# Feed-forward up-projection and convolution: two-matmul product for one operand half, conv and SiLU results held in paired 512-wide tiles, scratch slots rebalanced

A Trainium2 kernel in Tile, reviewed for correctness before it was run.

## The reference

~~~python
import jax, jax.numpy as jnp
from jax import lax
import numpy as np
D_MODEL = 1024
BATCH = 1
SEQ = 256
DEPTH = 2
HEAD_DIM = 64
SWA_Q_HEADS = 8
SWA_KV_HEADS = 2
SWA_WINDOW = 128
SB_HEADS = 8
SB_Q_BLOCK = 128
MOBA_HEADS = 8
MOBA_BLOCK = 256
MOBA_TOPK = 3
MOBA_Q_CHUNK = 16
BRANCH_WIDTH = 512
N_BRANCHES = 3
D_FF = 2816
CONV_WIDTH = 3
ROPE_THETA = 10000.0
RMS_EPS = 1e-6
IN_SIZES = (
    SWA_Q_HEADS * HEAD_DIM, SWA_KV_HEADS * HEAD_DIM, SWA_KV_HEADS * HEAD_DIM,
    SB_HEADS * HEAD_DIM, SB_HEADS * HEAD_DIM, SB_HEADS * HEAD_DIM,
    MOBA_HEADS * HEAD_DIM, MOBA_HEADS * HEAD_DIM, MOBA_HEADS * HEAD_DIM,
    N_BRANCHES * D_MODEL,
)
D_IN = sum(IN_SIZES)
kernel_name = "hybrid_gated_swa_stickbreak_moba_block"
def rmsnorm(x, g):
    xf = x.astype(jnp.float32)
    y = xf * lax.rsqrt(jnp.mean(xf * xf, axis=-1, keepdims=True) + RMS_EPS)
    return (y * g.astype(jnp.float32)).astype(x.dtype)
def rope_tables(seq):
    inv = ROPE_THETA ** (-jnp.arange(0, HEAD_DIM, 2, dtype=jnp.float32) / HEAD_DIM)
    ang = jnp.arange(seq, dtype=jnp.float32)[:, None] * inv[None, :]
    return jnp.cos(ang), jnp.sin(ang)
def apply_rope(x, cos, sin):
    x1, x2 = jnp.split(x.astype(jnp.float32), 2, axis=-1)
    c = cos[None, :, None, :]
    s = sin[None, :, None, :]
    return jnp.concatenate([x1 * c - x2 * s, x2 * c + x1 * s], axis=-1).astype(x.dtype)
def swa_sink_attention(q, k, v, sinks):
    B, S = q.shape[0], q.shape[1]
    W = SWA_WINDOW
    nblk = S // W
    G = SWA_Q_HEADS // SWA_KV_HEADS
    scale = HEAD_DIM ** -0.5
    qb = q.reshape(B, nblk, W, SWA_KV_HEADS, G, HEAD_DIM)
    kb = k.reshape(B, nblk, W, SWA_KV_HEADS, HEAD_DIM)
    vb = v.reshape(B, nblk, W, SWA_KV_HEADS, HEAD_DIM)
    pad = ((0, 0), (1, 0), (0, 0), (0, 0), (0, 0))
    kk = jnp.concatenate([jnp.pad(kb, pad)[:, :-1], kb], axis=2)
    vv = jnp.concatenate([jnp.pad(vb, pad)[:, :-1], vb], axis=2)
    scores = jnp.einsum('bnqhgd,bnkhd->bnhgqk', qb, kk).astype(jnp.float32) * scale
    qpos = jnp.arange(W)[:, None] + W
    kpos = jnp.arange(2 * W)[None, :]
    diff = qpos - kpos
    band = (diff >= 0) & (diff < W)
    blk = jnp.arange(nblk)[:, None, None]
    valid = band[None] & ((blk * W + kpos[None] - W) >= 0)
    scores = jnp.where(valid[None, :, None, None], scores, -jnp.inf)
    sink = sinks.astype(jnp.float32).reshape(SWA_KV_HEADS, G)[None, None, :, :, None, None]
    sink = jnp.broadcast_to(sink, scores.shape[:-1] + (1,))
    probs = jax.nn.softmax(jnp.concatenate([scores, sink], axis=-1), axis=-1)[..., :-1]
    out = jnp.einsum('bnhgqk,bnkhd->bnqhgd', probs.astype(v.dtype), vv)
    return out.reshape(B, S, SWA_Q_HEADS * HEAD_DIM)
def stick_breaking_attention(q, k, v):
    B, S, H, dh = q.shape
    nblk = S // SB_Q_BLOCK
    scale = dh ** -0.5
    q_blocks = q.reshape(B, nblk, SB_Q_BLOCK, H, dh).transpose(1, 0, 2, 3, 4)
    kpos = jnp.arange(S)
    def block(args):
        q_blk, i = args
        z = jnp.einsum('bqhd,bkhd->bhqk', q_blk, k).astype(jnp.float32) * scale
        qpos = i * SB_Q_BLOCK + jnp.arange(SB_Q_BLOCK)
        past = kpos[None, :] < qpos[:, None]
        log_beta = jax.nn.log_sigmoid(z)
        log_one_minus = jnp.where(past, jax.nn.log_sigmoid(-z), 0.0)
        remain = lax.cumsum(log_one_minus, axis=3, reverse=True) - log_one_minus
        w = jnp.where(past, jnp.exp(log_beta + remain), 0.0)
        return jnp.einsum('bhqk,bkhd->bqhd', w.astype(v.dtype), v)
    out = lax.map(block, (q_blocks, jnp.arange(nblk)))
    return out.transpose(1, 0, 2, 3, 4).reshape(B, S, H * dh)
def moba_attention(q, k, v):
    B, S, H, dh = q.shape
    nb = -(-S // MOBA_BLOCK)
    pad = nb * MOBA_BLOCK - S
    ksel = min(MOBA_TOPK, nb)
    scale = dh ** -0.5
    kp = jnp.pad(k, ((0, 0), (0, pad), (0, 0), (0, 0)))
    vp = jnp.pad(v, ((0, 0), (0, pad), (0, 0), (0, 0)))
    kb = kp.reshape(B, nb, MOBA_BLOCK, H, dh)
    vb = vp.reshape(B, nb, MOBA_BLOCK, H, dh)
    k_mean = jnp.mean(kb.astype(jnp.float32), axis=2)
    gate = jnp.einsum('bshd,bnhd->bhsn', q.astype(jnp.float32), k_mean)
    q_blk = jnp.arange(S) // MOBA_BLOCK
    past_blk = jnp.arange(nb)[None, :] < q_blk[:, None]
    gate = jnp.where(past_blk[None, None], gate, -jnp.inf)
    _, sel = lax.top_k(gate, ksel)
    sel_valid = sel < q_blk[None, None, :, None]
    C = MOBA_Q_CHUNK
    nchunk = S // C
    q_c = q.reshape(B, nchunk, C, H, dh).transpose(1, 0, 2, 3, 4)
    sel_c = sel.reshape(B, H, nchunk, C, ksel).transpose(2, 0, 1, 3, 4)
    valid_c = sel_valid.reshape(B, H, nchunk, C, ksel).transpose(2, 0, 1, 3, 4)
    kb_h = kb.transpose(0, 3, 1, 2, 4)
    vb_h = vb.transpose(0, 3, 1, 2, 4)
    gather = jax.vmap(jax.vmap(lambda blocks, idx: blocks[idx]))
    def chunk(args):
        q_blk, sel_blk, valid_blk, i = args
        t0 = i * C
        qpos = t0 + jnp.arange(C)
        own_start = (t0 // MOBA_BLOCK) * MOBA_BLOCK
        k_own = lax.dynamic_slice_in_dim(kp, own_start, MOBA_BLOCK, axis=1)
        v_own = lax.dynamic_slice_in_dim(vp, own_start, MOBA_BLOCK, axis=1)
        k_sel = gather(kb_h, sel_blk)
        v_sel = gather(vb_h, sel_blk)
        s_sel = jnp.einsum('bqhd,bhqnkd->bhqnk', q_blk, k_sel).astype(jnp.float32) * scale
        s_sel = jnp.where(valid_blk[..., None], s_sel, -jnp.inf).reshape(B, H, C, ksel * MOBA_BLOCK)
        s_own = jnp.einsum('bqhd,bkhd->bhqk', q_blk, k_own).astype(jnp.float32) * scale
        kpos_own = own_start + jnp.arange(MOBA_BLOCK)
        s_own = jnp.where(kpos_own[None, :] <= qpos[:, None], s_own, -jnp.inf)
        p = jax.nn.softmax(jnp.concatenate([s_sel, s_own], axis=-1), axis=-1)
        p_sel = p[..., :ksel * MOBA_BLOCK].reshape(B, H, C, ksel, MOBA_BLOCK).astype(v.dtype)
        p_own = p[..., ksel * MOBA_BLOCK:].astype(v.dtype)
        return (jnp.einsum('bhqnk,bhqnkd->bqhd', p_sel, v_sel)
                + jnp.einsum('bhqk,bkhd->bqhd', p_own, v_own))
    out = lax.map(chunk, (q_c, sel_c, valid_c, jnp.arange(nchunk)))
    return out.transpose(1, 0, 2, 3, 4).reshape(B, S, H * dh)
def causal_depthwise_conv(u, w, b):
    S = u.shape[1]
    up = jnp.pad(u, ((0, 0), (CONV_WIDTH - 1, 0), (0, 0)))
    out = b
    for tap in range(CONV_WIDTH):
        out = out + w[tap] * up[:, tap:tap + S]
    return out
def hybrid_layer(x, cos, sin, norm_mix, w_in, b_gate, sinks, w_branch, w_out,
                 norm_ffn, w_up, conv_w, conv_b, w_down):
    B, S, _ = x.shape
    h = rmsnorm(x, norm_mix)
    proj = h @ w_in
    points = np.cumsum(IN_SIZES)[:-1].tolist()
    qa, ka, va, qb, kb, vb, qc, kc, vc, gates = jnp.split(proj, points, axis=-1)
    heads = lambda t, n: t.reshape(B, S, n, HEAD_DIM)
    o_a = swa_sink_attention(apply_rope(heads(qa, SWA_Q_HEADS), cos, sin),
                             apply_rope(heads(ka, SWA_KV_HEADS), cos, sin),
                             heads(va, SWA_KV_HEADS), sinks)
    o_b = stick_breaking_attention(heads(qb, SB_HEADS), heads(kb, SB_HEADS), heads(vb, SB_HEADS))
    o_c = moba_attention(apply_rope(heads(qc, MOBA_HEADS), cos, sin),
                         apply_rope(heads(kc, MOBA_HEADS), cos, sin),
                         heads(vc, MOBA_HEADS))
    g = jax.nn.sigmoid(gates.reshape(B, S, N_BRANCHES, D_MODEL) + b_gate.reshape(N_BRANCHES, D_MODEL))
    merged = (g[:, :, 0] * (o_a @ w_branch[0])
              + g[:, :, 1] * (o_b @ w_branch[1])
              + g[:, :, 2] * (o_c @ w_branch[2]))
    x = x + merged @ w_out
    h = rmsnorm(x, norm_ffn)
    u = causal_depthwise_conv(h @ w_up, conv_w, conv_b)
    u_a, u_v = jnp.split(u, 2, axis=-1)
    return x + (jax.nn.silu(u_a) * u_v) @ w_down
def setup_inputs(seed: int = 0) -> dict:
    key = jax.random.key(seed)
    ks = jax.random.split(key, 13)
    f32 = jnp.float32
    nrm = lambda k, shape, s: jax.random.normal(k, shape, f32) * s
    return {
        "x": nrm(ks[0], (BATCH, SEQ, D_MODEL), 1.0),
        "norm_mix": 1.0 + nrm(ks[1], (DEPTH, D_MODEL), 0.02),
        "w_in": nrm(ks[2], (DEPTH, D_MODEL, D_IN), D_MODEL ** -0.5),
        "b_gate": nrm(ks[3], (DEPTH, N_BRANCHES * D_MODEL), 0.1),
        "sinks": nrm(ks[4], (DEPTH, SWA_Q_HEADS), 0.5),
        "w_branch": nrm(ks[5], (DEPTH, N_BRANCHES, BRANCH_WIDTH, D_MODEL), BRANCH_WIDTH ** -0.5),
        "w_out": nrm(ks[6], (DEPTH, D_MODEL, D_MODEL), D_MODEL ** -0.5),
        "norm_ffn": 1.0 + nrm(ks[7], (DEPTH, D_MODEL), 0.02),
        "w_up": nrm(ks[8], (DEPTH, D_MODEL, 2 * D_FF), D_MODEL ** -0.5),
        "conv_w": nrm(ks[9], (DEPTH, CONV_WIDTH, 2 * D_FF), CONV_WIDTH ** -0.5),
        "conv_b": nrm(ks[10], (DEPTH, 2 * D_FF), 0.01),
        "w_down": nrm(ks[11], (DEPTH, D_FF, D_MODEL), D_FF ** -0.5),
        "norm_final": 1.0 + nrm(ks[12], (D_MODEL,), 0.02),
    }
def reference(x, norm_mix, w_in, b_gate, sinks, w_branch, w_out, norm_ffn,
              w_up, conv_w, conv_b, w_down, norm_final):
    cos, sin = rope_tables(x.shape[1])
    for layer in range(DEPTH):
        x = hybrid_layer(x, cos, sin, norm_mix[layer], w_in[layer], b_gate[layer],
                         sinks[layer], w_branch[layer], w_out[layer], norm_ffn[layer],
                         w_up[layer], conv_w[layer], conv_b[layer], w_down[layer])
    return rmsnorm(x, norm_final)
_drawn_inputs = setup_inputs
def setup_inputs(seed=0):
    import zlib
    import numpy as np
    out = dict(_drawn_inputs(seed))
    spreads = {}
    factors = {'norm_mix': 3.702, 'sinks': 6.339, 'norm_ffn': 2.819, 'conv_b': 5.614, 'norm_final': 2.893}
    for name, (base, spread) in spreads.items():
        noise = np.random.default_rng([zlib.crc32(name.encode()), seed]).standard_normal(out[name].shape)
        drawn = base * np.exp(spread * noise) if base else spread * noise
        out[name] = __import__('jax').numpy.asarray(drawn.astype(out[name].dtype))
    for name, factor in factors.items():
        out[name] = (out[name] * factor).astype(out[name].dtype)
    return out
~~~

## The kernel before

This version passed the check below.

~~~python
from contextlib import ExitStack, nullcontext
import numpy as np
import concourse.bass as bass
import concourse.tile as tile
from concourse import mybir
from concourse._compat import with_exitstack
F32 = mybir.dt.float32
F32R = mybir.dt.float32r
BF = mybir.dt.bfloat16
AF = mybir.ActivationFunctionType
OP = mybir.AluOpType
AX = mybir.AxisListType
DEPTH = 2
D = 1024
S = 256
KT = 8
FF = 2816
NF = FF // 128
EPS = 1e-6
NEG = -1e30
CB = {"cq": 2304, "ck": 2816, "cv": 3328, "bq": 768, "bk": 1280, "bv": 1792, "aq": 0, "akv": 512}
BRANCHES = (1, 2, 0)
N_PIECE = 2 * 5 + 4 + 1 + 12 + 6 + 4 + 22 + 11
NORM = (5.0, 3.8, 1.4, 2.4)
ROT = (8.0, 4.0)
STICK = (4.0, 8.0, 2.0, 3.0, 10.0)
SOFT = (5.0, 3.0, 1.6, 1.5)
WARM = 10
def _halves(n):
    return np.concatenate([np.arange(0, n, 2), np.arange(1, n, 2)])
def _a(w, c, n=512):
    w, c = w[:, c : c + n][:, _halves(n)], 0
    return [w[512 * i : 512 * i + 512, c : c + n].reshape(4, 128, n).transpose(1, 0, 2).reshape(128, 4 * n) for i in range(2)]
def _b(w, c):
    return w[:, c : c + 256].reshape(8, 128, 2, 128).transpose(1, 2, 0, 3).reshape(128, 2048)
def _pack(w_in, w_branch, w_out, w_up, w_down):
    out = np.empty((DEPTH, N_PIECE, 128, 2048), np.float32)
    order = [0, 4, 1, 5, 2, 6, 3, 7]
    for l in range(DEPTH):
        wi = np.asarray(w_in[l])
        ps = []
        ps += _a(wi, CB["bv"])
        for n in ("bq", "bk"):
            ps += [_b(wi, CB[n]), _b(wi, CB[n] + 256)]
        for n in ("cq", "ck", "cv"):
            ps += _a(wi, CB[n])
        aq = wi[:, :512].reshape(D, 8, 64)[:, order].reshape(D, 512)
        ps += _a(aq, 0)
        p0, p1 = _a(wi, CB["akv"], 256)
        ps.append(np.concatenate([p0, p1], axis=1))
        for h in range(2):
            for i in BRANCHES:
                for c in range(2):
                    ps.append(_b(wi, 3840 + i * D + h * 512 + c * 256))
                wb = np.asarray(w_branch[l, i])[:, h * 512 : h * 512 + 512]
                if i == 0:
                    wb = wb.reshape(8, 64, 512)[order].reshape(512, 512)
                ps.append(wb.reshape(4, 128, 4, 128).transpose(1, 2, 0, 3).reshape(128, 2048))
        for i in range(4):
            ps.append(_b(np.asarray(w_out[l]), 256 * i))
        wu = np.asarray(w_up[l])
        for i in range(11):
            ps += [_b(wu, 256 * i), _b(wu, FF + 256 * i)]
        wd = np.asarray(w_down[l])
        if l < DEPTH - 1:
            wd = wd.reshape(NF, 128, KT, 128).transpose(1, 2, 0, 3).reshape(128, KT * NF * 128)
        else:
            wd = wd.reshape(NF * 128, 2, 512)[:, :, _halves(512)]
            wd = wd.reshape(NF, 128, D).transpose(1, 0, 2).reshape(128, NF * D)
        for i in range(11):
            ps.append(wd[:, 2048 * i : 2048 * i + 2048])
        assert len(ps) == N_PIECE
        for i, p in enumerate(ps):
            out[l, i] = p
    return out
def _constants():
    inv = np.float32(10000.0) ** (-np.arange(0, 64, 2, dtype=np.float32) / np.float32(64))
    ang = np.arange(S, dtype=np.float32)[:, None] * inv[None, :].astype(np.float32)
    c, s = np.cos(ang).astype(np.float32), np.sin(ang).astype(np.float32)
    cc, ss = np.concatenate([c, c], 1), np.concatenate([-s, s], 1)
    rope = np.stack([cc * np.float32(0.125), ss * np.float32(0.125), cc, ss], 1)
    rope = rope.reshape(2, 128, 4, 64).transpose(1, 0, 2, 3).reshape(128, 512).astype(np.float32)
    i = np.arange(128)
    causal = np.where(i[None, :] <= i[:, None], 0.0, NEG)
    window = np.where(i[None, :] > i[:, None], 0.0, NEG)
    strict_t = np.where(i[:, None] < i[None, :], 0.0, NEG)
    zero = np.zeros((128, 128))
    masks = np.concatenate([strict_t, zero, causal, window, causal], 1).astype(np.float32)
    fc = np.concatenate([np.eye(128), -(i[:, None] >= i[None, :]).astype(np.float32), -np.ones((128, 128))], 1).astype(np.float32)
    return rope, masks, fc
@with_exitstack
def trunk(ctx: ExitStack, tc: tile.TileContext, x, wpack, vecs, sinks, gain_out, rope, masks, fc, out):
    nc = tc.nc
    cp = ctx.enter_context(tc.tile_pool(name="cp", bufs=1))
    rawp = ctx.enter_context(tc.tile_pool(name="rawp", bufs=4))
    wp = ctx.enter_context(tc.tile_pool(name="wp", bufs=6))
    xp = ctx.enter_context(tc.tile_pool(name="xp", bufs=1))
    np_ = ctx.enter_context(tc.tile_pool(name="np", bufs=1))
    bp = ctx.enter_context(tc.tile_pool(name="bp", bufs=14))
    tp = ctx.enter_context(tc.tile_pool(name="tp", bufs=2))
    sp_ = ctx.enter_context(tc.tile_pool(name="sp", bufs=2))
    pm = ctx.enter_context(tc.tile_pool(name="pm", bufs=4, space=bass.MemoryType.PSUM))
    pa = ctx.enter_context(tc.tile_pool(name="pa", bufs=4, space=bass.MemoryType.PSUM))
    f3 = lambda a, n=S: a.rearrange("p (k n) -> p k n", n=n)
    def mm(n=512):
        t = pm.tile([128, 512], F32, name="mm", tag="mm")
        return t
    def at():
        return pa.tile([128, 512], F32, name="at", tag="at")
    def blk(dt=F32):
        return bp.tile([128, 1024], dt, name="blk", tag="blk")
    def blk2():
        return blk(F32R).rearrange("p (k h j i) -> p k h j i", k=2, h=2, j=2)
    def parts(mov, k):
        return mov[k // 2][:, k % 2] if isinstance(mov, list) else mov[:, k]
    def turns(v):
        return (v if len(v.shape) == 3 else v.rearrange("p (h i) -> p h i", h=2)).rearrange("p h i -> p i h")
    def unturn(v):
        return v.rearrange("p (i h) -> p h i", h=2) if len(v.shape) == 2 else v.rearrange("p a (i h) -> p a h i", h=2)
    def halves(v):
        return v.rearrange("p (h i) -> p h i", h=2) if len(v.shape) == 2 else v.rearrange("p a (h i) -> p a h i", h=2)
    def half(n=512):
        t = tp.tile([128, 512], F32, name="half", tag="half", bufs=5)
        return t[:, :n]
    def quarter():
        return tp.tile([128, S], F32, name="quarter", tag="quarter", bufs=8)
    clock, tasks, held = [0.0], [], [0]
    def matmul(out, lhsT, rhs, **kw):
        n = 1
        for k in rhs.shape[1:]:
            n *= k
        clock[0] += n / 2400 * (4 if lhsT.dtype == F32 else 1)
        return nc.tensor.matmul(out, lhsT, rhs, **kw)
    def transpose(out, in_):
        clock[0] += 0.11
        nc.tensor.transpose(out, in_, ident)
    def spawn(gen):
        tasks.append([0.0, gen])
        return tasks[-1]
    def resume(task):
        try:
            task[0] = next(task[1]) + clock[0]
        except StopIteration as e:
            tasks.remove(task)
            task[1] = None
    def tick():
        for task in list(tasks):
            if clock[0] >= task[0]:
                resume(task)
                break
    def finish(*ts):
        for task in ts:
            while task[1] is not None:
                resume(task)
    nc.scalar.preload_act_table_set("natural_log_exp_and_others")
    NG = 2 * DEPTH * KT
    gx = xp.tile([128, NG + KT * S], F32, name="gx")
    xT = gx[:, NG:].rearrange("p (k n) -> p k n", k=KT)
    first = [rawp.tile([128, 2048], F32, name="raw", tag="raw") for _ in range(2)]
    for q, a, b in ((nc.scalar, 0, 1), (nc.scalar, 1, 2), (nc.gpsimd, 2, 4), (nc.gpsimd, 4, 6), (nc.gpsimd, 6, 8)):
        c = slice(NG + a * S if a else 0, NG + b * S)
        q.dma_start(gx[:, c], x[:, c])
    for i, a, b in ((0, 0, 1), (0, 1, 2), (0, 2, 4), (1, 0, 2), (1, 2, 4)):
        c = slice(a * 512, b * 512)
        nc.sync.dma_start(first[i][:, c], wpack[0, i, :, c])
    still = cp.tile([128, 512], BF, name="still")
    nc.vector.memset(still, 0.0)
    idle = at()
    for i in range(WARM):
        nc.tensor.matmul(idle, still[:, :128], still, start=True, stop=True)
    fct = cp.tile([128, 384], F32, name="fct")
    nc.sync.dma_start(fct, fc)
    ident = fct[:, 0:128]
    vec = cp.tile([128, DEPTH * 200], F32, name="vec")
    mkt = cp.tile([128, 5, 128], F32, name="mkt")
    rot = cp.tile([128, 2, 4, 64], F32, name="rot")
    sk = cp.tile([128, DEPTH * 8], F32, name="sk")
    def late_constants():
        nc.sync.dma_start(mkt, masks.rearrange("p (m n) -> p m n", m=5))
        nc.sync.dma_start(rot, rope.rearrange("p (t k d) -> p t k d", t=2, k=4))
        nc.sync.dma_start(vec, vecs)
        nc.sync.dma_start(sk, bass.AP(tensor=sinks.tensor, offset=sinks.offset, ap=[[0, 128], [1, DEPTH * 8]]))
    mhalf = cp.tile([128, 1], F32, name="mhalf")
    nc.vector.memset(mhalf, -0.5)
    ones = cp.tile([128, 1], F32, name="ones")
    nc.vector.memset(ones, 1.0)
    nU = cp.tile([128, 256], F32R, name="nU")
    power = sp_.tile([128, 2], F32, name="rn", tag="rn")
    nc.gpsimd.memset(power, 1.0)
    nc.gpsimd.tensor_tensor(power, power, mhalf.to_broadcast([128, 2]), OP.pow)
    def col(l, j):
        return vec[:, l * 200 + j : l * 200 + j + 1]
    def gain(i, k):
        return gx[:, i * KT + k : i * KT + k + 1]
    def new_cut():
        return [wp.tile([128, 1024], F32R, name=n, tag=n) for n in ("whi", "wlo")]
    def weights(l, i, n=1024):
        r = rawp.tile([128, 2048], F32, name="raw", tag="raw")
        nc.sync.dma_start(r, wpack[l, i])
        w = [new_cut() for _ in range(2)]
        for a in range(0, 2048, n):
            hi, lo = (q[:, a % 1024 : a % 1024 + n] for q in w[a // 1024])
            split(hi, lo, r[:, a : a + n])
        return lambda a, n: [q[:, a % 1024 : a % 1024 + n] for q in w[a // 1024]]
    def split(hi, lo, src):
        a = nc.scalar.activation(hi, src, AF.Copy)
        return a, nc.vector.tensor_tensor(lo, src, hi.bitcast(F32), OP.subtract)
    def grow(st, gi, k, ps, squares=True):
        xk = xT[:, k, :]
        if ps is not None:
            for c in range(0, ps.shape[-1], S):
                nc.vector.tensor_tensor(halves(xk), unturn(ps[:, c : c + S]), halves(xk), OP.add)
        if k == 0:
            st["h"] = np_.tile([128, KT, 2, 2, 128], F32R, name="xg", tag="xg")
        hi, lo = (st["h"][:, k, :, j, :] for j in range(2))
        xk = (halves, unturn)[gi % 2](xk)
        a = nc.scalar.activation(hi, xk, AF.Copy, scale=gain(gi, k))
        b = nc.vector.scalar_tensor_tensor(lo, xk, gain(gi, k), hi.bitcast(F32), op0=OP.mult, op1=OP.subtract)
        if squares:
            square(st, k)
        return a, b
    def square(st, k):
        if k == 0:
            st["sum"] = np_.tile([128, S], F32, name="ssum", tag="ssum")
            nc.scalar.activation(st["sum"], xT[:, k, :], AF.Square)
        else:
            sq = quarter()
            nc.scalar.activation(sq, xT[:, k, :], AF.Square)
            nc.vector.tensor_tensor(st["sum"], st["sum"], sq, OP.add)
    def scales(st):
        p = at()
        for t in range(2):
            nc.tensor.matmul(p[:, t : t + 1], st["sum"][:, t * 128 : t * 128 + 128], ones, start=True, stop=True,
                             skip_group_check=True)
        v = sp_.tile([128, 2], F32, name="var", tag="var")
        nc.vector.tensor_scalar(v, p[:, 0:2], 1.0 / D, EPS, op0=OP.mult, op1=OP.add)
        rn = sp_.tile([128, 2], F32, name="rn", tag="rn")
        nc.gpsimd.tensor_tensor(rn, v, mhalf.to_broadcast([128, 2]), OP.pow)
        return rn
    def spread(rn):
        p = at()
        for t in range(2):
            nc.tensor.matmul(p[:, t * 128 : t * 128 + 128], rn[:, t : t + 1].to_broadcast([128, 128]), ident, start=True,
                             stop=True, skip_group_check=True)
        rb = np_.tile([128, S], F32, name="rb", tag="rb")
        nc.vector.tensor_copy(rb, p[:, :S])
        return rb
    def norm_scales(st, wait, gap=NORM[2]):
        yield wait
        st["col"] = scales(st)
        yield gap
        st["row"] = spread(st["col"])
    def scaled(gi, rb):
        h = np_.tile([128, KT, 2, 2, 128], F32R, name="hs", tag="hs")
        order = (halves, unturn)[gi % 2]
        rp = order(rb)
        for c in range(4):
            n = half().rearrange("p (k h i) -> p k h i", k=2, h=2)
            d = slice(2 * c, 2 * c + 2)
            if c == 3:
                nc.gpsimd.tensor_tensor(n, order(xT[:, d, :]), rp.unsqueeze(1).to_broadcast([128, 2, 2, 128]), OP.mult)
                for k in range(2 * c, 2 * c + 2):
                    hi, lo = (h[:, k, :, j, :] for j in range(2))
                    nc.scalar.activation(hi, n[:, k % 2], AF.Copy, scale=gain(gi, k))
                    nc.vector.scalar_tensor_tensor(lo, n[:, k % 2], gain(gi, k), hi.bitcast(F32), op0=OP.mult, op1=OP.subtract)
                continue
            for k in range(2):
                nc.vector.scalar_tensor_tensor(n[:, k], order(xT[:, 2 * c + k, :]), gain(gi, 2 * c + k), rp, op0=OP.mult, op1=OP.mult)
            split(h[:, d, :, 0, :], h[:, d, :, 1, :], n)
        return h
    def three(ps, lh, ll, rh, rl, first, last):
        ps, rh, rl = ps.rearrange("p (i h) -> p i h", h=2), turns(rh), turns(rl)
        matmul(ps, lh, rh, start=first, stop=False)
        matmul(ps, lh, rl, start=False, stop=False)
        matmul(ps, ll, rh, start=False, stop=last)
        tick()
    def two(ps, lh, ll, v, first, last):
        both = v.rearrange("p h j i -> p (j i) h")
        matmul(f3(ps, 2), lh, both, start=first, stop=False)
        matmul(f3(ps[:, :S], 2), ll, turns(v[:, :, 0, :]), start=False, stop=last)
        tick()
    def product(ps, lh, ll, v, first, last):
        if ps.shape[-1] == 2 * S:
            two(ps, lh, ll, v, first, last)
        else:
            three(ps, lh, ll, v[:, :, 0, :], v[:, :, 1, :], first, last)
    def gemm_a(l, i, act, n=512):
        ws = [weights(l, i)] + ([weights(l, i + 1)] if n == 512 else [])
        per = 2048 // n
        ps = [mm(), mm()]
        for t, k in [(t, k) for k in range(8) for t in range(2)]:
            wh, wl = ws[k // per](k % per * n, n)
            three(ps[t][:, :n], act[:, k, t, 0, :], act[:, k, t, 1, :], wh, wl, k == 0, k == 7)
        return ps
    def gemm_b(w, f, mov, ps, nk=8, ks=None):
        for k in ks or range(nk):
            product(ps, *w((f * nk + k) * 128, 128), parts(mov, k), k == 0, k == nk - 1)
    def rotary(dst, ps, t, nh, kind):
        v = ps.rearrange("p (h d) -> p h d", d=64)
        a, b = dst, half(nh * 64)
        av, bv = (q.rearrange("p (h d) -> p h d", d=64) for q in (a, b))
        co = rot[:, t, kind : kind + 1, :].to_broadcast([128, nh, 64])
        nc.vector.tensor_tensor(av, v, co, OP.mult)
        for s in range(2):
            si = rot[:, t, kind + 1 : kind + 2, s * 32 : s * 32 + 32].to_broadcast([128, nh, 32])
            nc.vector.tensor_tensor(bv[:, :, s * 32 : s * 32 + 32], v[:, :, 32 - s * 32 : 64 - s * 32], si, OP.mult)
        nc.vector.tensor_tensor(dst, a, b, OP.add)
    def rotated(dst, ps, nh, kind):
        n = nh // 2
        gs = [half(nh * 64) for _ in range(2)]
        for t, g in enumerate(gs):
            rotary(g, ps[t][:, : nh * 64], t, nh, kind)
        yield ROT[0]
        for t, g in enumerate(gs):
            while held[0] > 3:
                yield 1.0
            p = at()
            for j in range(n):
                transpose(p[:, j * 128 : j * 128 + 128], g[:, j * 128 : j * 128 + 128])
            full, hi, lo = dst
            p = f3(p[:, : n * 128], 128)
            if t == 0:
                nc.vector.tensor_copy(full, p)
            if kind or t:
                c = slice(t * 128, t * 128 + 128) if kind else slice(0, 128)
                split(hi[:, :, c], lo[:, :, c], p)
            yield ROT[1]
    def head_rows(r):
        return slice(r * 64, r * 64 + 64)
    def attend(o_, wt, v, vcol):
        os_ = [at() for _ in range(2)]
        for b, o in enumerate(os_):
            for pp in range(2):
                p = 2 * b + pp
                for w, kt, q, st, en in ((0, 0, 0, True, True), (1, 0, 1, True, False), (2, 1, 1, False, True)):
                    for r in range(2):
                        c = slice(r * 512 + p * 128, r * 512 + p * 128 + 128)
                        matmul(o[head_rows(r), pp * 256 + q * 128 : pp * 256 + q * 128 + 128], v[:, kt, vcol(p, r) : vcol(p, r) + 64],
                               wt[w][:, c], start=st, stop=en, skip_group_check=True)
        for b, o in enumerate(os_):
            split(o_[b][:, :, :, 0, :], o_[b][:, :, :, 1, :], halves(f3(o)))
        yield 1.0
    def attend_shared(o_, wt, v):
        os_ = [at() for _ in range(2)]
        for b, o in enumerate(os_):
            for w, kt, q, st, en in ((0, 0, 0, True, True), (1, 0, 1, True, False), (2, 1, 1, False, True)):
                for r in range(2):
                    c = r * 512 + b * 256
                    matmul(f3(o)[head_rows(r), :, q * 128 : q * 128 + 128], v[:, kt, r * 64 : r * 64 + 64],
                           f3(wt[w][:, c : c + 256], 128), start=st, stop=en, skip_group_check=True)
        for b, o in enumerate(os_):
            split(o_[b][:, :, :, 0, :], o_[b][:, :, :, 1, :], halves(f3(o)))
        yield 1.0
    def stick(o_, qT, kT, v):
        wt = [blk() for _ in range(3)]
        z, sp = {}, {}
        def logits(j, kt, q):
            z[j] = [at() for _ in range(2)]
            held[0] += 2
            for p in range(4):
                for r in range(2):
                    matmul(z[j][r][:, p * 128 : p * 128 + 128], kT[head_rows(r), p, kt * 128 : kt * 128 + 128],
                           qT[head_rows(r), p, q * 128 : q * 128 + 128], start=p == 0, stop=False, skip_group_check=True)
            sp[j] = []
            for zz in z[j]:
                if kt == q:
                    zv = zz.rearrange("p (h q) -> p h q", h=4)
                    nc.vector.tensor_tensor(zv, zv, mkt[:, 0:1, :].to_broadcast([128, 4, 128]), OP.add)
                e = half()
                nc.scalar.activation(e, zz, AF.Abs)
                nc.scalar.activation(e, e, AF.Exp, scale=-1.0)
                nc.scalar.activation(e, e, AF.Ln, bias=1.0)
                s = half()
                nc.vector.scalar_tensor_tensor(s, zz, 0.0, e, op0=OP.max, op1=OP.add)
                ab = blk(F32R)
                split(halves(ab[:, :512]), halves(ab[:, 512:]), unturn(s))
                sp[j].append(ab)
        def remains(j, terms):
            for r in range(2):
                for u, k in terms:
                    for m in range(2):
                        matmul(f3(z[j][r], 2), u, turns(sp[k][r][:, m * 512 : m * 512 + 512]), start=False, stop=(u is terms[-1][0] and m == 1),
                               skip_group_check=True)
                nc.scalar.activation(wt[j][:, r * 512 : r * 512 + 512], z[j][r], AF.Exp)
            held[0] -= 2
        low, every = nU[:, 0:128], nU[:, 128:256]
        logits(2, 1, 1)
        yield STICK[0]
        logits(1, 0, 1)
        yield STICK[1]
        remains(2, [(low, 2)])
        yield STICK[2]
        remains(1, [(low, 1), (every, 2)])
        yield STICK[2]
        logits(0, 0, 0)
        yield STICK[4]
        remains(0, [(low, 0)])
        yield STICK[3]
        yield from attend(o_, wt, v, lambda p, r: (2 * p + r) * 64)
    def softmax(o_, qT, kT, kp, v, vcol, masks_q, sink):
        mx = sp_.tile([128, 16], F32, name="mx", tag="mx")
        sm = sp_.tile([128, 16], F32, name="sm", tag="sm")
        nm = sp_.tile([128, 16], F32, name="nm", tag="nm")
        P = {}
        banks = {}
        for units in (((0, 0), (1, 0)), ((1, 2),)):
            for q, b in units:
                n = (4, 2)[q]
                w = 512 // n
                banks[q, b] = [at(), at()]
                for i in range(n):
                    for m, (x, y) in enumerate(((0, 0),) if q == 0 else ((1, 1), (1, 2), (2, 1))):
                        for r in range(2):
                            matmul(banks[q, b][r][:, i * w : i * w + w], qT[x][head_rows(r), b + i, :],
                                   kT[y][head_rows(r), kp(b + i), :], start=i == 0 and m == 0, stop=q == 0 or m == 2,
                                   skip_group_check=True)
            for q, b in units:
                n = (4, 2)[q]
                w = 512 // n
                for r, s in enumerate(banks[q, b]):
                    c = r * 4 + b
                    cc = slice(q * 8 + c, q * 8 + c + n)
                    if b == 0:
                        P[q, r] = blk()
                    e = P[q, r][:, b * 256 : b * 256 + 512]
                    heads = lambda v: v.rearrange("p (n w) -> p n w", n=n)
                    if q == 0:
                        nc.vector.tensor_tensor(heads(e), heads(s), masks_q[q].unsqueeze(1).to_broadcast([128, n, w]), OP.add)
                        nc.vector.tensor_reduce(mx[:, cc], heads(e), axis=AX.X, op=OP.max)
                        if sink is not None:
                            nc.vector.tensor_tensor(mx[:, cc], mx[:, cc], sink[:, c : c + n], OP.max)
                    else:
                        for i in range(n):
                            j = q * 8 + c + i
                            nc.vector.tensor_tensor_reduce(out=e[:, i * w : i * w + w], in0=s[:, i * w : i * w + w], in1=masks_q[q], scale=1.0,
                                                           scalar=NEG if sink is None else sink[:, c + i : c + i + 1], op0=OP.add, op1=OP.max,
                                                           accum_out=mx[:, j : j + 1])
                    nc.vector.tensor_scalar(nm[:, cc], mx[:, cc], -1.0, None, op0=OP.mult)
                    for i in range(n):
                        j = q * 8 + c + i
                        nc.scalar.activation(e[:, i * w : i * w + w], e[:, i * w : i * w + w], AF.Exp, bias=nm[:, j : j + 1],
                                             accum_out=sm[:, j : j + 1])
                    if sink is not None:
                        es = sp_.tile([128, 8], F32, name="es", tag="es")
                        nc.vector.tensor_tensor(es[:, :n], sink[:, c : c + n], nm[:, cc], OP.add)
                        nc.scalar.activation(es[:, :n], es[:, :n], AF.Exp)
                        nc.vector.tensor_tensor(sm[:, cc], sm[:, cc], es[:, :n], OP.add)
                    rc = sp_.tile([128, 4], F32, name="rc", tag="rc")
                    nc.vector.reciprocal(rc[:, :n], sm[:, cc])
                    if q == 0:
                        nc.vector.tensor_tensor(heads(e), heads(e), rc[:, :n].unsqueeze(2).to_broadcast([128, n, w]), OP.mult)
                    else:
                        for i in range(n):
                            nc.vector.tensor_scalar(e[:, i * w : i * w + w], e[:, i * w : i * w + w], rc[:, i : i + 1], None, op0=OP.mult)
            yield SOFT[0]
        yield SOFT[1]
        wt = [blk() for _ in range(3)]
        for blkid in range(3):
            ts = [at() for _ in range(2)]
            for r, t in enumerate(ts):
                for p in range(4):
                    o = p * 128 if blkid == 0 else p * 256 + (blkid - 1) * 128
                    transpose(t[:, p * 128 : p * 128 + 128], P[min(blkid, 1), r][:, o : o + 128])
            for r, t in enumerate(ts):
                w = wt[blkid][:, r * 512 : r * 512 + 512]
                if r:
                    nc.scalar.activation(w, t, AF.Copy)
                else:
                    nc.vector.tensor_copy(w, t)
            yield SOFT[2]
        yield SOFT[3]
        yield from attend(o_, wt, v, vcol) if vcol else attend_shared(o_, wt, v)
    last = DEPTH - 1
    ctx.enter_context(tc.manual_schedule(engines={mybir.EngineType.PE}))
    for l in range(DEPTH):
        pc = 0
        vB = f3(blk(), 512)
        if l == 0:
            st = {}
            ps = [mm(), mm()]
            for k in range(KT):
                with ExitStack() as es:
                    for q in pair if k else ():
                        es.enter_context(tc.issue_after(q.ins))
                    pair = grow(st, 0, k, None, squares=False)
                c = slice((k % 2) * 512, (k % 2) * 512 + 512)
                if k % 2 == 0:
                    wh, wl = new_cut()
                with tc.issue_after(pair[0].ins), tc.issue_after(pair[1].ins):
                    pair = split(wh[:, c], wl[:, c], first[k // 4][:, (k % 4) * 512 : (k % 4) * 512 + 512])
                for t in range(2):
                    three(ps[t], st["h"][:, k, t, 0, :], st["h"][:, k, t, 1, :], wh[:, c], wl[:, c], k == 0, k == 7)
            ahead = weights(l, 2)
            for k in range(KT):
                square(st, k)
            nc.scalar.activation(nU, fct[:, 128:384], AF.Copy)
        else:
            ps = gemm_a(l, pc, st["h"])
        h = st["h"]
        pc += 2
        vps = ps
        qkB, pend = [], []
        for n in range(2):
            d = f3(blk())
            for c in range(2):
                w = ahead if l == 0 and pc == 2 else weights(l, pc)
                pc += 1
                ps = [(at if n == 0 and c == 1 else mm)() for _ in range(2)]
                if n == 0 and c == 0:
                    tn = spawn(norm_scales(st, NORM[0], NORM[2] if l else NORM[3]))
                for f in range(2):
                    gemm_b(w, f, h, ps[f][:, :S])
                pend += [(2 * c + f, ps[f]) for f in range(2)]
                if n == 0 and c == 0:
                    continue
                if n == 0 and c == 1:
                    finish(tn)
                    rn, rb = st["col"], st["row"]
                    for t in range(2):
                        nc.scalar.activation(vB[:, t, :], vps[t], AF.Copy, scale=rn[:, t : t + 1])
                for f, p in pend:
                    nc.vector.scalar_tensor_tensor(halves(d[:, f, :]), unturn(p[:, :S]), 0.125 if n == 0 else 1.0, halves(rb),
                                                   op0=OP.mult, op1=OP.mult)
                pend = []
            qkB.append(d)
        if l == 0:
            late_constants()
        h = scaled(2 * l, rb)
        if l:
            with tc.issue_after(last_silu.ins):
                nc.scalar.preload_act_table_set("natural_log_exp_and_others")
        new_o = lambda: [blk2() for _ in range(2)]
        oA, oB, oC = (new_o() for _ in range(3))
        ready, done = set(), set()
        def attention():
            yield from stick(oB, qkB[0], qkB[1], vB)
            done.add("B")
            while "C" not in ready or tr[1][1]:
                yield 1.0
            yield from softmax(oC, qkC[0], qkC[1], lambda p: p, vC, lambda p, r: (2 * p + r) * 64, (mkt[:, 2, :], mkt[:, 1:3, :]), None)
            done.add("C")
            while "A" not in ready or tq[1] or tk[1]:
                yield 1.0
            yield from softmax(oA, qA, kA, lambda p: 0, vA, None, (mkt[:, 4, :], mkt[:, 3:5, :]),
                               sk[:, l * 8 : l * 8 + 8])
            done.add("A")
        def until(x):
            while x not in done:
                resume(attn)
        attn = spawn(attention())
        xr = np_.tile([128, 4096], F32R, name="xr", tag="xg")
        x0, x1 = xr[:, :2048], xr[:, 2048:]
        fC = blk()
        qkC = [(f3(fC[:, 0:512], 128), f3(x0[:, 0:512], 128), f3(x0[:, 512:1024], 128)),
               (f3(fC[:, 512:1024], 128), f3(x1[:, 0:1024]), f3(x1[:, 1024:2048]))]
        tr = []
        for n in range(2):
            ps = gemm_a(l, pc, h)
            pc += 2
            tr.append(spawn(rotated(qkC[n], ps, 8, 2 * n)))
        ps = gemm_a(l, pc, h)
        pc += 2
        vC = f3(blk(), 512)
        for t in range(2):
            nc.scalar.activation(vC[:, t, :], ps[t], AF.Copy)
        ready.add("C")
        ps = gemm_a(l, pc, h)
        pc += 2
        fA, rA = blk(), blk(F32R)
        qA = (f3(fA[:, 0:512], 128), f3(rA[:, 0:512], 128), f3(rA[:, 512:1024], 128))
        tq = spawn(rotated(qA, ps, 8, 0))
        ps = gemm_a(l, pc, h, n=256)
        pc += 1
        rk = blk(F32R)
        kA = (f3(fA[:, 512:640], 128), f3(rk[:, 0:256]), f3(rk[:, 256:512]))
        vA = f3(fA[:, 640:896], 128)
        tk = spawn(rotated(kA, ps, 2, 2))
        for t in range(2):
            nc.scalar.activation(vA[:, t, :], ps[t][:, 128:256], AF.Copy)
        ready.add("A")
        mg = []
        for hf in range(2):
            m, mp = blk(), [blk2() for _ in range(2)]
            for i in BRANCHES:
                sg = blk()
                for c in range(2):
                    w = weights(l, pc)
                    pc += 1
                    for f in range(2):
                        p = mm()
                        gemm_b(w, f, h, p if hf else p[:, :S])
                        j = 2 * c + f
                        b = col(l, 176 + i * 8 + hf * 4 + j)
                        g = sg[:, j * S : j * S + S]
                        nc.scalar.activation(g, p[:, :S], AF.Identity, bias=b)
                        if hf:
                            nc.vector.tensor_tensor(g, p[:, S:], g, OP.add)
                nc.scalar.activation(sg, sg, AF.Sigmoid)
                w = weights(l, pc)
                pc += 1
                until("ABC"[i])
                for f in range(4):
                    p = mm()
                    gemm_b(w, f, (oA, oB, oC)[i], p[:, :S], nk=4)
                    c = slice(f * S, f * S + S)
                    if i == BRANCHES[0]:
                        nc.vector.tensor_tensor(m[:, c], p[:, :S], sg[:, c], OP.mult)
                    else:
                        u = quarter()
                        nc.vector.tensor_tensor(u, p[:, :S], sg[:, c], OP.mult)
                        nc.vector.tensor_tensor(m[:, c], m[:, c], u, OP.add)
                    if i == BRANCHES[-1] and f % 2:
                        c = slice((f - 1) * S, f * S + S)
                        split(mp[f // 2][:, :, :, 0, :], mp[f // 2][:, :, :, 1, :], unturn(f3(m[:, c])))
            mg += mp
        st = {}
        for fs in ((0, 1, 2, 3), (4, 5), (6, 7)):
            w = [weights(l, pc + i) for i in range(len(fs) // 2)]
            pc += len(w)
            ps = [mm() if f < 6 else mm()[:, :S] for f in fs]
            for r in range(2):
                for f, p in zip(fs, ps):
                    for k in range(4 * r, 4 * r + 4):
                        product(p, *w[(f - fs[0]) // 2]((f % 2 * 8 + k) * 128, 128), parts(mg, k), k == 0, k == 7)
            for f, p in zip(fs, ps):
                grow(st, 2 * l + 1, f, p)
        h = st["h"]
        tn = spawn(norm_scales(st, NORM[1]))
        gT = []
        def conv(ps, a, i, raw):
            for f in range(2):
                j, p = a * NF + 2 * i + f, ps[f]
                if raw:
                    q = quarter()
                    nc.vector.tensor_tensor(q, p[:, :S], rb, OP.mult)
                    p = q
                u = quarter()
                nc.scalar.activation(u, p[:, :S], AF.Identity, scale=col(l, 88 + j), bias=col(l, 132 + j))
                nc.vector.scalar_tensor_tensor(u[:, 1:S], p[:, 0 : S - 1], col(l, 44 + j), u[:, 1:S], op0=OP.mult, op1=OP.add)
                nc.vector.scalar_tensor_tensor(u[:, 2:S], p[:, 0 : S - 2], col(l, j), u[:, 2:S], op0=OP.mult, op1=OP.add)
                us.append(u)
        ahead = None
        for i in range(11):
            us, pend = [], []
            for a in range(2):
                if (i, a) == (1, 1):
                    h = hs
                w = ahead or weights(l, pc, n=1024 if i else 512)
                ahead = None
                pc += 1
                ps = [(at if a == 0 or i == 10 else mm)() for _ in range(2)]
                if i == 0 and a == 0:
                    gemm_b(w, 0, h, ps[0][:, :S], ks=range(7))
                    gemm_b(w, 1, h, ps[1][:, :S], ks=range(7))
                    for f in range(2):
                        gemm_b(w, f, h, ps[f][:, :S], ks=[7])
                    finish(tn)
                    rb = st["row"]
                    hs = scaled(2 * l + 1, rb)
                else:
                    for f in range(2):
                        gemm_b(w, f, h, ps[f][:, :S])
                if i == 0:
                    pend.append((ps, a))
                    if a == 0:
                        continue
                else:
                    pend = [(ps, a)]
                if i == 0 and a:
                    ahead = weights(l, pc)
                for ps, a in pend:
                    conv(ps, a, i, h is not hs)
            for f in range(2):
                k = 2 * i + f
                if k % 2 == 0:
                    gT.append(blk2())
                sa = quarter()
                last_silu = nc.scalar.activation(sa, us[f], AF.Silu)
                g = quarter()
                nc.vector.tensor_tensor(g, sa, us[2 + f], OP.mult)
                split(*(parts(gT, k)[:, :, j, :] for j in range(2)), halves(g))
            if l == last and i == 3:
                xe = np_.tile([128, 4096], F32, name="xe", tag="xg")
                xn, gB = f3(xe[:, : 2 * D], D), xe[:, 2 * D : 3 * D]
                nc.sync.dma_start(gB, bass.AP(tensor=gain_out.tensor, offset=gain_out.offset, ap=[[0, 128], [1, D]]))
            if l == last and 4 <= i < 8:
                t, c = divmod(i - 4, 2)
                p = mm()
                for j in range(4):
                    transpose(p[:, j * 128 : j * 128 + 128], xT[:, 4 * c + j, t * 128 : t * 128 + 128])
                nc.scalar.activation(xn[:, t, c * 512 : c * 512 + 512], p, AF.Copy)
        if l < last:
            st = {}
            for f in range(KT):
                p = mm() if f < KT - 1 else mm()[:, :S]
                for k in range(NF):
                    j = f * NF + k
                    if j % 16 == 0:
                        w = weights(l, pc)
                        pc += 1
                    product(p, *w((j % 16) * 128, 128), parts(gT, k), k == 0, k == NF - 1)
                grow(st, 2 * l + 2, f, p)
        assert pc == N_PIECE - (11 if l == last else 0)
    ps = [[mm(), mm()] for _ in range(2)]
    ws = [weights(last, pc + i) for i in range(NF // 2)]
    tail = NF - 4
    order = [(t, c, k) for k in range(tail) for t in range(2) for c in range(2)]
    order += [(t, c, k) for t in range(2) for c in range(2) for k in range(tail, NF)]
    for t, c, k in order:
        wh, wl = ws[k // 2]((k % 2) * 1024 + c * 512, 512)
        three(ps[t][c], parts(gT, k)[:, t, 0, :], parts(gT, k)[:, t, 1, :], wh, wl, k == 0, k == NF - 1)
        if k < NF - 1:
            continue
        if c == 0:
            y = blk()
            ss = sp_.tile([128, 2], F32, name="ss", tag="ss")
            v = sp_.tile([128, 1], F32, name="v", tag="v")
        cs = slice(c * 512, c * 512 + 512)
        nc.vector.tensor_tensor(xn[:, t, cs], ps[t][c], xn[:, t, cs], OP.add)
        nc.scalar.activation(half(), xn[:, t, cs], AF.Square, accum_out=ss[:, c : c + 1])
        nc.vector.tensor_tensor(y[:, cs], xn[:, t, cs], gB[:, cs], OP.mult)
        if c == 0:
            nc.vector.tensor_scalar(v, ss[:, 0:1], 1.0 / D, EPS, op0=OP.mult, op1=OP.add)
            continue
        nc.vector.scalar_tensor_tensor(v, ss[:, 1:2], 1.0 / D, v, op0=OP.mult, op1=OP.add)
        r = sp_.tile([128, 1], F32, name="r", tag="r")
        nc.gpsimd.tensor_tensor(r, v, mhalf, OP.pow)
        for c in range(2):
            cs = slice(c * 512, c * 512 + 512)
            if c == 0:
                nc.scalar.activation(y[:, cs], y[:, cs], AF.Copy, scale=r[:, 0:1])
            else:
                nc.vector.tensor_scalar(y[:, cs], y[:, cs], r[:, 0:1], None, op0=OP.mult)
            (nc.scalar if c == 0 else nc.sync).dma_start(out[0, t * 128 : t * 128 + 128, cs], y[:, cs])
def kernel(x, norm_mix, w_in, b_gate, sinks, w_branch, w_out, norm_ffn, w_up, conv_w, conv_b, w_down, norm_final):
    import concourse.bacc as bacc
    from concourse.bass_utils import run_bass_kernel_spmd
    rope, masks, fc = _constants()
    vecs = np.concatenate(
        [np.asarray(conv_w).reshape(DEPTH, 132, 128), np.asarray(conv_b).reshape(DEPTH, 44, 128), np.asarray(b_gate).reshape(DEPTH, 24, 128)], 1)
    nm, nf = np.asarray(norm_mix), np.asarray(norm_ffn)
    gains = np.stack([nm[0], nf[0], nm[1], nf[1]]).reshape(2 * DEPTH * KT, 128).T
    xt = np.asarray(x).reshape(S, KT, 128).transpose(2, 1, 0).reshape(128, KT * S)
    vecs = np.ascontiguousarray(vecs.transpose(2, 0, 1).reshape(128, DEPTH * 200))
    arrays = {
        "x": np.ascontiguousarray(np.concatenate([gains, xt], 1)),
        "wpack": _pack(w_in, w_branch, w_out, w_up, w_down),
        "vecs": vecs,
        "sinks": np.ascontiguousarray(np.asarray(sinks).reshape(-1)),
        "gain_out": np.ascontiguousarray(norm_final),
        "rope": rope,
        "masks": masks,
        "fc": fc,
    }
    nc = bacc.Bacc("TRN2", target_bir_lowering=False, num_devices=1)
    ins = {}
    for name, a in arrays.items():
        ins[name] = nc.dram_tensor(f"in_{name}", a.shape, mybir.dt.from_np(a.dtype), kind="ExternalInput").ap()
    out = nc.dram_tensor("out", (1, S, D), F32, kind="ExternalOutput").ap()
    with tile.TileContext(nc) as tc:
        trunk(tc, *ins.values(), out)
    r = run_bass_kernel_spmd(nc, [{f"in_{k}": a for k, a in arrays.items()}], core_ids=[0])
    return r.results[0]["out"]
~~~

## The change

The change cuts TensorE instruction count in the up-projection. From trip 2 on, the gate half uses the two-matmul form, which leaves the hi and lo partial sums in the two halves of one PSUM bank; `conv` then adds them. Both feature tiles of a conv result share one 512-wide `half` tile, so SiLU, the product and the hi/lo split each run once per trip instead of twice. The scratch pool moves from 5 half / 8 quarter slots to 7 / 4, using the same bytes.

~~~diff
--- before.py
+++ after.py
@@ -119,12 +119,12 @@
         return v.rearrange("p (i h) -> p h i", h=2) if len(v.shape) == 2 else v.rearrange("p a (i h) -> p a h i", h=2)
     def halves(v):
         return v.rearrange("p (h i) -> p h i", h=2) if len(v.shape) == 2 else v.rearrange("p a (h i) -> p a h i", h=2)
     def half(n=512):
-        t = tp.tile([128, 512], F32, name="half", tag="half", bufs=5)
+        t = tp.tile([128, 512], F32, name="half", tag="half", bufs=7)
         return t[:, :n]
     def quarter():
-        return tp.tile([128, S], F32, name="quarter", tag="quarter", bufs=8)
+        return tp.tile([128, S], F32, name="quarter", tag="quarter", bufs=4)
     clock, tasks, held = [0.0], [], [0]
     def matmul(out, lhsT, rhs, **kw):
         n = 1
         for k in rhs.shape[1:]:
@@ -627,19 +627,24 @@
         h = st["h"]
         tn = spawn(norm_scales(st, NORM[1]))
         gT = []
         def conv(ps, a, i, raw):
+            us.append(half())
             for f in range(2):
                 j, p = a * NF + 2 * i + f, ps[f]
                 if raw:
                     q = quarter()
                     nc.vector.tensor_tensor(q, p[:, :S], rb, OP.mult)
                     p = q
-                u = quarter()
+                elif p.shape[-1] == 2 * S:
+                    q = quarter()
+                    nc.scalar.activation(q, p[:, S:], AF.Copy)
+                    nc.vector.tensor_tensor(q, p[:, :S], q, OP.add)
+                    p = q
+                u = us[-1][:, f * S : f * S + S]
                 nc.scalar.activation(u, p[:, :S], AF.Identity, scale=col(l, 88 + j), bias=col(l, 132 + j))
                 nc.vector.scalar_tensor_tensor(u[:, 1:S], p[:, 0 : S - 1], col(l, 44 + j), u[:, 1:S], op0=OP.mult, op1=OP.add)
                 nc.vector.scalar_tensor_tensor(u[:, 2:S], p[:, 0 : S - 2], col(l, j), u[:, 2:S], op0=OP.mult, op1=OP.add)
-                us.append(u)
         ahead = None
         for i in range(11):
             us, pend = [], []
             for a in range(2):
@@ -658,9 +663,9 @@
                     rb = st["row"]
                     hs = scaled(2 * l + 1, rb)
                 else:
                     for f in range(2):
-                        gemm_b(w, f, h, ps[f][:, :S])
+                        gemm_b(w, f, h, ps[f] if a == 0 and i > 1 else ps[f][:, :S])
                 if i == 0:
                     pend.append((ps, a))
                     if a == 0:
                         continue
@@ -669,17 +674,13 @@
                 if i == 0 and a:
                     ahead = weights(l, pc)
                 for ps, a in pend:
                     conv(ps, a, i, h is not hs)
-            for f in range(2):
-                k = 2 * i + f
-                if k % 2 == 0:
-                    gT.append(blk2())
-                sa = quarter()
-                last_silu = nc.scalar.activation(sa, us[f], AF.Silu)
-                g = quarter()
-                nc.vector.tensor_tensor(g, sa, us[2 + f], OP.mult)
-                split(*(parts(gT, k)[:, :, j, :] for j in range(2)), halves(g))
+            gT.append(blk2())
+            g = half()
+            last_silu = nc.scalar.activation(g, us[0], AF.Silu)
+            nc.vector.tensor_tensor(g, g, us[1], OP.mult)
+            split(*(gT[i][:, :, :, j, :] for j in range(2)), halves(f3(g)))
             if l == last and i == 3:
                 xe = np_.tile([128, 4096], F32, name="xe", tag="xg")
                 xn, gB = f3(xe[:, : 2 * D], D), xe[:, 2 * D : 3 * D]
                 nc.sync.dma_start(gB, bass.AP(tensor=gain_out.tensor, offset=gain_out.offset, ap=[[0, 128], [1, D]]))
~~~

## The check

The check is the build for the chip, then a run in the instruction-level simulator with its race detector on. The run must end, and the outputs must be finite and agree with the reference within bounds. The ways it can end:

A. it passes
B. a data race: two accesses to the same memory (SBUF, PSUM or DRAM) that nothing orders, a PSUM bank conflict among them
C. a semaphore race: a wait that different increments can meet, or an increment or clear that is not ordered with a wait and can change what the wait sees
D. deadlock or hang: instructions wait on each other for ever, whether the build finds the cycle, the simulator stops, or the run times out
E. NaN or inf turns up in an output or on the way
F. wrong values: finite, but they differ from the reference by more than the check allows
G. a read of memory that was never written or still holds another tile's data, or an access out of bounds
H. the build refuses the kernel: no space, an operand or instruction that the hardware rules do not allow, or a check of the builder such as low-precision accumulation
I. the chip stops the program with an error

## The review, before the run

**SBUF space and slots.** A `half` is 2 KiB per partition and a `quarter` is 1 KiB. Before, the two tags took 5·2 + 8·1 = 18 KiB; now they take 7·2 + 4·1 = 18 KiB, so the pool does not grow. A trip takes three halves (two in `us`, one `g`), and `scaled` takes four more in trip 0. All are released in program order, so seven slots suffice. In `conv` a quarter lives from its DVE or ACT write to the last tap of the same `f`, so four slots are enough. No slot cycle was found.

**Shapes of the merged tail.** `us[0]` and `us[1]` are [128, 512] with `f` outermost. `halves(f3(g))` is [128, 2, 2, 128], and `gT[i][:, :, :, j, :]` of a `blk2` is also [128, 2, 2, 128]. The later `parts(gT, k)` reads `gT[k // 2][:, k % 2]`, which matches. In-place `tensor_tensor(g, g, us[1])` is elementwise on identical patterns and is safe.

**Conv taps.** Each `u` is its own 256-column slice, so the shifted taps cannot run from one feature into the next.

**Two-matmul form.** `two` writes columns (j, i, h), so `p[:, :S]` and `p[:, S:]` carry the same token order and may be added. ACT moves the upper half to SBUF first, so the DVE add has only one PSUM input. One `start` opens the bank and covers all 512 columns; the third product accumulates onto columns whose bits are set. This is sound for `a == 0 and i > 1`.

**Which tiles take the new branch.** This is the least trusted place. The producer chooses the width per call: `gemm_b(w, f, h, ps[f] if a == 0 and i > 1 else ps[f][:, :S])`. The slice is only an argument. The list still holds what `(at if a == 0 or i == 10 else mm)()` returned, and both helpers return the whole [128, 512] tile. `pend = [(ps, a)]` hands those full tiles to `conv`.

The consumer tests `elif p.shape[-1] == 2 * S`. With S = 256 that is 512 == 512, which is true for every non-raw tile. The test cannot tell a two-product bank from a three-product bank.

Walking the trips:
- (0,0) and (0,1): `h is not hs`, so the raw branch runs, which reads only `p[:, :S]`.
- (1,0): still raw.
- (1,1): `h = hs`, so raw is False. The product goes through `three` into `ps[f][:, :S]`, columns 0–255. `conv` then runs `nc.scalar.activation(q, p[:, S:], AF.Copy)` on columns 256–511, which no instruction wrote for this tile.
- (i,1) for every later `i`: the same fault. (i,0) for `i > 1` is correct.

What lies there is another tile's data. The output projection keeps four `mm` tiles open for `fs = (0, 1, 2, 3)` and writes all 512 columns of each, so all four banks of `pm` hold old upper halves. Per the Trainium skill's PSUM page, a starting matmul clears the written bits of the bank but leaves bytes it does not write as they were. The simulator refuses a read of bytes belonging to an earlier tile, so it should stop at layer 0, trip (1,1). If it did not, the stale projection sums would be added to the value half and the output would be wrong.

The branch merge code uses the same idea safely, because there `if hf` guards both the full-width product and the read of `p[:, S:]`.

**Ordering.** The read depends on the matmuls in the same bank through Tile's tracking, so it is ordered; this is not a race. No manual semaphores are touched.

**Numerics.** The gate half keeps the same three products (hi·hi, hi·lo, lo·hi), summed in a different order, which is harmless.

Chances: A 2%, B 2%, C 1%, D 2%, E 3%, F 6%, G 81%, H 2%, I 1%.

Forecast: G

## The result

The version read memory that it had not written, or went out of bounds.

~~~text
RuntimeError: Attempt to read data for psum tensor mm_3116 (id: 132) accessed memory that's potentially conflicting with
  - mm_2621 (line 106, id: 118)
~~~

## The repair

A later version passed the same check. Against the failing version:

~~~diff
--- before.py
+++ after.py
@@ -627,7 +627,7 @@
         h = st["h"]
         tn = spawn(norm_scales(st, NORM[1]))
         gT = []
-        def conv(ps, a, i, raw):
+        def conv(ps, a, i, raw, both):
             us.append(half())
             for f in range(2):
                 j, p = a * NF + 2 * i + f, ps[f]
@@ -635,7 +635,7 @@
                     q = quarter()
                     nc.vector.tensor_tensor(q, p[:, :S], rb, OP.mult)
                     p = q
-                elif p.shape[-1] == 2 * S:
+                elif both:
                     q = quarter()
                     nc.scalar.activation(q, p[:, S:], AF.Copy)
                     nc.vector.tensor_tensor(q, p[:, :S], q, OP.add)
@@ -674,7 +674,7 @@
                 if i == 0 and a:
                     ahead = weights(l, pc)
                 for ps, a in pend:
-                    conv(ps, a, i, h is not hs)
+                    conv(ps, a, i, h is not hs, a == 0 and i > 1)
             gT.append(blk2())
             g = half()
             last_silu = nc.scalar.activation(g, us[0], AF.Silu)
~~~

## Which parts matter

Each of these was run through the same check:

- the repair without its part at lines 638 to 638 (from `elif p.shape[-1] == 2 * S:`) of the failing version: read memory that it had not written, or went out of bounds, as before

## Why

**The fault.** The producer and the consumer decide "two products or three" from different things. The producer decides in the call:

`gemm_b(w, f, h, ps[f] if a == 0 and i > 1 else ps[f][:, :S])`

That slice is only an argument. The list `ps` still holds the whole [128, 512] tiles that `mm()` and `at()` return, and `pend = [(ps, a)]` passes those on. The consumer decides with:

`elif p.shape[-1] == 2 * S:`

S is 256, so this is 512 == 512 for every tile that reaches it. The test is false in no trip, and only the `raw` branch before it hides that.

**The first trip that goes wrong.** Trips (0,0), (0,1) and (1,0) run with `h is not hs` true and read only `p[:, :S]`. At (1,1), `h = hs` has run, so `raw` is False. The producer has used `three` on columns 0–255, since `a == 0 and i > 1` is false. `conv` then executes `nc.scalar.activation(q, p[:, S:], AF.Copy)` on columns 256–511, which nothing wrote for this tile.

**The tool's message.** It names `mm_3116` (id 132) as the tile read and `mm_2621` (id 118) as the older owner of the bytes. Counting PSUM tiles of layer 0 from 1:

| Tiles | Count | Running total |
|---|---|---|
| `idle`, V of branch B, Q/K of branch B | 1 + 2 + 8 | 11 |
| `scales` and `spread` | 2 | 13 |
| `stick` | 6 + 2 | 21 |
| five `gemm_a` calls, four `rotated` tasks | 10 + 8 | 39 |
| two `softmax` calls | 14 + 14 | 67 |
| gates and branch products | 2 · 3 · 8 | 115 |

The output projection then takes 116–123, so 118 is its `f = 2`, a full-width tile. Trip (0,0) takes 124 and 125, `scales` and `spread` 126 and 127, (0,1) 128 and 129, (1,0) 130 and 131. Tile 132 is the first `mm` of (1,1).

With four `pm` banks used in turn, the third bank goes to `f = 2`, then `f = 6`, then tile 132. `f = 6` is `mm()[:, :S]` and wrote only the lower half, so the upper bytes still belong to `f = 2`. That the ids number tiles in this way is inferred from the match; the tool does not say so. Counting from 0 would give `f = 3` and the second `mm` of (1,1), but `conv` reads the upper half of the first `mm` before that of the second; the fault would be the same.

**The repair.** The line `elif both:`, with `a == 0 and i > 1` passed at the call, gives the consumer the producer's own condition. The upper half is read exactly when `two` wrote it. This is a cure: no unwritten column is read, and the repaired version passed the whole check, values included.

The run without the part at line 638 failed as before, so that line is the one that counts. The changed signature and call only carry the flag; neither was run alone. The slot counts, the merged 512-wide SiLU tail and the two-product form stay in the repaired version, which passed, so none of them is the fault in itself.

**Not settled.** How far the numbers would have drifted had the read been allowed was not run.

## On a chip

Yes, as wrong values without an error: the Trainium skill's PSUM page says a starting matmul clears the written bits and leaves unwritten bytes with their old data, readable by ScalarE, so the old upper half would be added to the value half. In layer 0 those bytes are mostly hi·lo correction sums, which may be small; in the last layer the transposes of `xT` fill whole `mm` banks, so full-sized values could be added. This rests on that page and the code; it was not run.

## The review in hindsight

The forecast was right, and so was the place. The deciding step was to separate the argument from the list: "The slice is only an argument. The list still holds what `(at if a == 0 or i == 10 else mm)()` returned". The trip walk then led to "layer 0, trip (1,1)", and the tile count agrees with the ids in the message. Naming the output projection's full-width tiles of `fs = (0, 1, 2, 3)` as the older owner also fits id 118.

One thinly grounded step, not shown to be false, is the fallback claim that "the stale projection sums would be added to the value half and the output would be wrong". In `two`, columns 256–511 receive only the product of the high weights with the low activation part, a correction term and not the main sum. In layer 0 the added amount could therefore be small. The stronger ground was the last layer, where `transpose(p[:, j * 128 : j * 128 + 128], ...)` fills all 512 columns of `mm` tiles that the value half later reuses. The forecast did not depend on this.

## What to carry to other kernels

When a producer picks between a full and a partial write by slicing at the call, check that the consumer's branch follows the same choice; the shape of a whole tile shows what was allocated, not what was written. In a change that adds a second form beside an old one, evaluate the consumer's test for a tile of each form and see that it differs. In PSUM a starting matmul clears the written bits of its bank in the quadrants it writes but leaves the bytes it does not write as they were, so reading past the written columns can return an earlier tile's data.
